# A change to a kernel

A Trainium2 kernel in raw Bass. Each change is traced through the code before it is run; then its result is given, and at the end why.

## The inputs

From the reference program:

~~~python
D_MODEL = 1024
BATCH = 1
SEQ = 512
DEPTH = 2
MEM_LEN = 256
ROPE_THETA = 10000.0
EPS = 1e-6
Q_BLOCK = 128
MAX_POS_OFFSET = 4096
DIFF_HEADS = 8
DIFF_HEAD_DIM = 64
DIFF_V_DIM = 2 * DIFF_HEAD_DIM
DIFF_QK_W = DIFF_HEADS * 2 * DIFF_HEAD_DIM
DIFF_V_W = DIFF_HEADS * DIFF_V_DIM
MLA_HEADS = 8
MLA_Q_LORA = 384
MLA_KV_LORA = 256
MLA_NOPE_DIM = 64
MLA_ROPE_DIM = 32
MLA_V_DIM = 64
MLA_QK_DIM = MLA_NOPE_DIM + MLA_ROPE_DIM
MLA_V_W = MLA_HEADS * MLA_V_DIM
CROSS_HEADS = 4
CROSS_HEAD_DIM = 128
CROSS_W = CROSS_HEADS * CROSS_HEAD_DIM
N_BRANCHES = 3
D_FF = 4 * D_MODEL
IN_SIZES = (DIFF_QK_W, DIFF_QK_W, DIFF_V_W, MLA_Q_LORA, MLA_KV_LORA + MLA_ROPE_DIM, CROSS_W, N_BRANCHES * D_MODEL)
IN_WIDTH = sum(IN_SIZES)
DEPTH_2 = 1
SSM_INNER = D_MODEL
SSM_HEAD_DIM = 64
SSM_HEADS = SSM_INNER // SSM_HEAD_DIM
SSM_GROUPS = 2
SSM_STATE = 128
SSM_CONV = 5
SSM_CHUNK = 128
SSM_CONV_DIM = SSM_INNER + 2 * SSM_GROUPS * SSM_STATE
RWKV_DIM = D_MODEL // 2
RWKV_HEAD_DIM = 64
def setup_inputs(seed=0):
    out = dict(first_inputs(seed))
    for name, value in second_inputs(seed + 1).items():
        if name != "x":
            out[name + "_2"] = value
    return out
def setup_inputs(seed=0):
    import zlib
    import numpy as np
    out = dict(_drawn_inputs(seed))
    spreads = {}
    factors = {'g_mix': 4.432,
     'b_gate': 8.0,
     'diff_q_gain': 8.0,
     'diff_k_gain': 7.803,
     'diff_lambda': 3.395,
     'diff_out_gain': 7.355,
     'mla_qa_gain': 8.0,
     'mla_kva_gain': 8.0,
     'mla_q_gain': 8.0,
     'mla_k_gain': 8.0,
     'mem_gain': 8.0,
     'cross_q_gain': 8.0,
     'cross_k_gain': 8.0,
     'g_mlp': 2.686,
     'ssm_conv_b_2': 14.863,
     'ssm_d_2': 46.119,
     'ssm_norm_w_2': 17.463,
     'rwkv_w_up_2': 3.852,
     'rwkv_a0_2': 4.105,
     'rwkv_a_up_2': 6.58,
     'rwkv_k_k_2': 183.653,
     'rwkv_k_a_2': 3.062,
     'rwkv_ln_w_2': 35.291,
     'rwkv_ln_b_2': 64.0,
     'hgrn_norm_w_2': 32.038,
     'ssm_dt_bias_2': 22.16,
     'ssm_a_log_2': 23.888,
     'rwkv_r_k_2': 7.155,
     'norm2_w_2': 8.0}
    for name, (base, spread) in spreads.items():
        noise = np.random.default_rng([zlib.crc32(name.encode()), seed]).standard_normal(out[name].shape)
        drawn = base * np.exp(spread * noise) if base else spread * noise
        out[name] = __import__('jax').numpy.asarray(drawn.astype(out[name].dtype))
    for name, factor in factors.items():
        out[name] = (out[name] * factor).astype(out[name].dtype)
    return out
~~~

## The kernel

This version passes the check below. Parts that the changes do not touch are left out, as marked.

~~~python
import math
import numpy as np
import concourse.bass as bass
from concourse import mybir
F32 = mybir.dt.float32
F32R = mybir.dt.float32r
I32 = mybir.dt.int32
U32 = mybir.dt.uint32
ALU = mybir.AluOpType
ACT = mybir.ActivationFunctionType
AX = mybir.AxisListType
P = 128
# ... lines 13 to 15 left out
KD = D // P
NT = S // P
# ... lines 18 to 35 left out
RC = 64
# ... lines 37 to 61 left out
class Lane:
    def __init__(self, c, name, engine):
        self.c, self.name, self.e = c, name, engine
        self.told, self.seen, self.end = {}, {}, None
# ... lines 66 to 86 left out
        self.end = (sem, value)
        return sem, 1
    def step(self):
        self.told["step"] = self.told.get("step", 0) + 1
        self.end = (self.c.semaphore(f"{self.name}_step"), self.told["step"])
# ... lines 92 to 99 left out
def all_at(name):
    return [("pe at", name), ("act at", name), ("dve at", name)]
class Chip:
# ... lines 103 to 118 left out
        self.turns = dict.fromkeys(self.rings, 0)
        self.slots = {}
        self.stream = Stream(self)
    def semaphore(self, name):
# ... lines 123 to 170 left out
class Plan:
    def __init__(self):
        self.origin, self.now, self.entries = 0, 0, []
    def begin(self):
        self.origin, self.now = self.origin + self.now, 0
# ... lines 176 to 179 left out
    def at(self, stage, times, later=0):
        times = [self.origin + time for time in times]
        self.entries.append((times, stage, later if isinstance(later, list) else [later] * len(times)))
    def beside(self, stage, start, end, later=0):
        self.at(stage, (start + 0.5 + i * (end - start) / stage.n for i in range(stage.n)), later)
    def alone(self, stage):
        self.beside(stage, self.now - 0.9, self.now - 0.8)
# ... lines 187 to 197 left out
    def __init__(self, c, name):
        self.c, self.name = c, name
# ... lines 200 to 204 left out
    def act(self):
        return self.stamp(self.c.ac)
    def dve(self):
        return self.stamp(self.c.ve)
class Stream:
    def __init__(self, c):
        self.c = c
        self.loads, self.units, self.issued = [], [], 0
        self.at = {"act": 0, "dve": 0}
        self.next, self.holder = 0, [None] * BLOCKS
# ... lines 215 to 220 left out
        before = [self.holder[b] for b in mine if self.holder[b] is not None]
        self.loads.append((src, k, n, self.next * 1024, max(before, default=-1)))
        self.next = (self.next + blocks) % BLOCKS
        first = len(self.units)
# ... lines 225 to 228 left out
    def features(self, src):
        k, n, units = src.shape[0] // P, src.shape[1], []
        each = min(n, 1024 // (k * P) * P)
        for at in range(0, n, each):
# ... lines 233 to 241 left out
        _, k, n, at, _ = self.loads[load]
# ... lines 243 to 276 left out
class Tokens(Stage):
    def __init__(self, c, tag, xT, chunks, src, sink, ready=(), tiles=NT, ring="gemm", together=NT, tile_ready=lambda t: ()):
        self.c, self.tag, self.xT, self.chunks, self.sink, self.ready, self.tiles = c, tag, xT, chunks, sink, ready, tiles
        self.ring, self.cols, self.tile_ready = ring, src.shape[1], tile_ready
# ... lines 281 to 288 left out
    def pe(self):
# ... lines 290 to 294 left out
        for n, u, t, first, final in self.steps():
# ... lines 296 to 308 left out
            for j in range(part):
                k = k0[u] + j
                last = k == self.chunks - 1
# ... lines 312 to 322 left out
    def ahead(self, n, u):
        last = self.units[-1]
# ... lines 325 to 331 left out
    def sp(self):
        for n, u, t, first, final in self.steps():
            if first and (n == len(self.passes) - 1 or u == self.units[0]):
                self.c.stream.sp(u)
            if final:
                self.sink.sp(t)
# ... lines 338 to 354 stand in the diff
class Sink:
    def act(self, f, key, got):
        pass
    def dve(self, f, key, got):
        pass
    def sp(self, f):
        pass
class Features(Stage):
    def __init__(self, c, tag, xT, chunks, src, sink, ready=(), first=0, ring="gemm", late=None):
        self.ring = ring
# ... lines 365 to 372 left out
    def steps(self):
        for cols, each, ready in self.parts:
            for f, u in self.units:
                for k in range(0, self.chunks, each):
                    final = k + each == self.chunks
# ... lines 378 to 381 left out
        for f, u, cols, ready, chunks, first, final, done in self.steps():
# ... lines 383 to 396 left out
        for f, u, _, _, _, first, _, done in self.steps():
# ... lines 398 to 403 left out
        for f, u, _, _, _, first, _, done in self.steps():
# ... lines 405 to 410 left out
        for f, u, _, _, _, first, _, done in self.steps():
# ... lines 412 to 417 left out
    def __init__(self, c, dst, free=(), by="both"):
        self.c, self.dst, self.free, self.by = c, dst, free, by
# ... lines 420 to 437 left out
    def __init__(self, c, dst, after):
        self.c, self.dst, self.after = c, dst, after
    def dve(self, t, key, got):
        ve, dst = self.c.ve, self.dst(t)
        ve.wait_ge("filled", *key)
        ve.wait_all(self.after(t))
        ve.e.tensor_tensor(dst, dst, got, ALU.add).then_inc(*ve.frees(*key))
# ... lines 445 to 447 left out
    def __init__(self, c, tag, n, src, out, ready=(), free=(), scale=None, pair=False, ring="work",
                 by="both"):
        self.c, self.tag, self.n, self.src, self.out = c, tag, n, src, out
        self.ready, self.free, self.scale, self.pair, self.ring, self.by = ready, free, scale, pair, ring, by
# ... lines 452 to 461 left out
        at = 0
# ... lines 463 to 503 left out
    def act(self):
        for j in range(self.n):
            self.act_one(j)
            yield
    def dve(self):
        for j in range(self.n):
            self.dve_one(j)
            yield
    def done(self):
        return [("emptied", self.tag, j) for j in range(self.n)]
class Root:
    def __init__(self, c, tag, sums, n, eps=EPS, bank=None, halves=None):
        self.c, self.tag, self.sums, self.n, self.eps, self.bank, self.halves = c, tag, sums, n, eps, bank, halves
# ... lines 517 to 542 left out
class Norm(Stage):
    def __init__(self, c, tag, x, x_ready, gain, gain_ready, xT, xn, sums, free, tiles=NT, ring="work", squared=False, eps=EPS):
        self.c, self.tag, self.x, self.x_ready = c, tag, x, x_ready
        self.xn, self.sums, self.free, self.tiles = xn, sums, free, tiles
        self.squared = squared
        self.root = Root(c, tag, sums[:, 0:tiles], D, eps)
        self.turn = Turn(c, tag, KD, lambda k: [xn[:, t, k * P:(k + 1) * P] for t in range(tiles)],
                         lambda k: tuple(part[k][:, 0:tiles * P] for part in xT),
                         ready=[("row_normed", tag, t) for t in range(tiles)], free=[*free, *gain_ready],
                         scale=lambda k: gain[:, k:k + 1], pair=True, ring=ring)
# ... lines 553 to 557 left out
    def act(self):
# ... lines 559 to 561 left out
        for t in [] if self.squared else range(self.tiles):
            ac.wait_all(self.x_ready(t))
# ... lines 564 to 574 left out
    def dve(self):
# ... lines 576 to 579 left out
        for t in range(0, self.tiles, 2):
            ve.wait_all(self.x_ready(t))
            ve.e.tensor_scalar(self.xn[:, t, :], self.x[:, t, :], self.sums[:, t:t + 1], None,
                               ALU.mult).then_inc(*ve.tell("row_normed_dve", self.tag, t))
            self.c.values[("row_normed", self.tag, t)] = ve.end
        yield
# ... lines 586 to 595 stand in the diff
    IN_PAIRS = [(kind, t) for n in (0, 2) for kind, t in (("first", n), ("second", n), ("first", n + 1), ("second", n + 1), ("turn", n), ("turn", n + 1))]
    n = len(ORDER)
    def __init__(self, c, tag, x_ready, gain, gain_in, dumps, xg, free, cells_free, store=None, ring="work", pairs=False):
        self.order, self.together = (self.IN_PAIRS, 2) if pairs else (self.ORDER, 1)
        self.c, self.tag, self.x_ready, self.gain, self.gain_in = c, tag, x_ready, gain, gain_in
        self.dumps, self.xg, self.free, self.cells_free, self.store, self.ring = dumps, xg, free, cells_free, store, ring
        self.sums = [c.tile_sums[:, h * NT:(h + 1) * NT] for h in range(2)]
        self.roots = {t: Root(c, f"{tag} {t}", self.sums[0][:, t:t + self.together], D, halves=[x[:, t:t + self.together] for x in self.sums])
                      for t in range(0, NT, self.together)}
    def halves(self, x):
# ... lines 606 to 610 left out
    def sp(self):
        for kind, t in self.order:
            if kind == "second" and self.store:
                for h in range(2):
                    self.c.sp.wait_all(self.x_ready(t, h))
                name = f"x_stored {t}"
                self.c.sp.e.dma_start(self.store(t), self.c.x[:, t, :]).then_inc(*self.c.sp.tell(name, self.tag, by=16))
# ... lines 618 to 620 left out
        for kind, t in self.order:
# ... lines 622 to 630 left out
    def act(self):
        c, ac = self.c, self.c.ac
        ac.wait_all(self.cells_free)
        for kind, t in self.order:
            if kind != "turn":
                h = ("first", "second").index(kind)
                ac.wait_all(self.x_ready(t, h))
# ... lines 638 to 647 left out
    def dve(self):
        c, ve = self.c, self.c.ve
        ve.wait_all(self.cells_free)
        for kind, t in self.order:
            if kind != "turn":
                h = ("first", "second").index(kind)
                x, gain, xg = (self.halves(y)[h] for y in (c.x[:, t, :], self.gain, self.xg[:, t, :]))
                ve.wait_all(self.gain_in)
                ve.wait_all(self.x_ready(t, h))
                ve.e.tensor_tensor(xg, x, gain, ALU.mult).then_inc(*ve.tell("gained", self.tag, t, h))
                if kind == "second" and t % self.together == self.together - 1:
# ... lines 659 to 662 left out
                    for j in some:
                        for g in range(2):
                            xg = self.halves(self.xg[:, j, :])[g]
                            ve.wait_ge("gained", self.tag, j, g)
                            ve.e.tensor_scalar(xg, xg, self.sums[0][:, j:j + 1], None, ALU.mult).then_inc(*ve.tell("scaled", self.tag, j, g))
# ... lines 668 to 674 left out
    def done(self, t=None):
        return [("emptied", self.tag, j, g) for j in (range(NT) if t is None else (t,)) for g in range(2)]
# ... lines 677 to 679 left out
class FinalNorm(Stage):
    n = NT
    def __init__(self, c, x_ready, gain, gain_in, dumps, out):
        self.c, self.x_ready, self.gain, self.gain_in, self.dumps, self.out = c, x_ready, gain, gain_in, dumps, out
        self.sums = [c.tile_sums[:, h * NT:(h + 1) * NT] for h in range(2)]
        self.roots = [Root(c, f"final {t}", self.sums[0][:, t:t + 1], D, halves=[x[:, t:t + 1] for x in self.sums]) for t in range(NT)]
    def act(self):
        c, ac = self.c, self.c.ac
        for t in range(NT):
            for h in range(2):
                ac.wait_all(self.x_ready(t, h))
# ... lines 691 to 695 left out
    def dve(self):
        c, ve = self.c, self.c.ve
        ve.wait_all(self.gain_in)
        for t in range(NT):
            ve.wait_ge("final_squares", t, 1)
            self.roots[t].dve()
            for h in range(2):
                ve.wait_all(self.x_ready(t, h))
            ve.e.scalar_tensor_tensor(c.x[:, t, :], c.x[:, t, :], self.sums[0][:, t:t + 1], self.gain, ALU.mult, ALU.mult).then_inc(*ve.tell("final", t))
            yield
    def sp(self):
        sp = self.c.sp
        for t in range(NT):
            sp.wait_ge("final", t)
# ... lines 710 to 712 left out
    def __init__(self, c, tag, x, heads, dim, sums, ready, free, angles=None, before=None):
        self.c, self.tag, self.x, self.heads, self.dim, self.ready, self.free = c, tag, x, heads, dim, ready, free
        self.angles, self.before = angles, before
# ... lines 716 to 770 left out
    def done(self):
        return [("rotated" if self.angles else "head_normed", self.tag, t) for t in range(self.tiles)]
# ... lines 773 to 783 left out
    def __init__(self, c, tag, src, dst, angles, ready, free):
        self.c, self.tag, self.src, self.dst, self.angles, self.ready, self.free = c, tag, src, dst, angles, ready, free
# ... lines 786 to 793 left out
    def done(self):
        return [("shared_key", self.tag, NT - 1)]
class LatentNorm(Stage):
    def __init__(self, c, tag, x, width, sums, ready, free):
        self.c, self.tag, self.x, self.width, self.sums, self.ready, self.free = c, tag, x, width, sums, ready, free
        self.root = Root(c, tag, sums, width)
        self.n = 2 * NT + 1
# ... lines 801 to 823 left out
    def done(self):
        return [("latent_normed", self.tag, t) for t in range(NT)]
class Attention(Stage):
    def __init__(self, c, tag, units, out, ready, free):
        self.c, self.tag, self.units, self.out, self.ready, self.free = c, tag, units, out, ready, free
        self.n = len(units) + 4
# ... lines 830 to 909 left out
    def done(self):
        return [("emptied", self.tag, "values", m) for m in range(max(0, len(self.units) - 4), len(self.units))]
class DifferenceAttention(Stage):
    def __init__(self, c, tag, units, out, minus_lambda, ready, free):
        self.c, self.tag, self.units, self.out, self.minus_lambda, self.ready, self.free = c, tag, units, out, minus_lambda, ready, free
        self.n = len(units) + 4
# ... lines 916 to 1009 left out
    def done(self):
        return [("emptied", self.tag, "values", m) for m in range(max(0, len(self.units) - 4), len(self.units))]
class GateSink(Sink):
    def __init__(self, c, tag, half_bias, left, free):
        self.c, self.tag, self.half_bias, self.left, self.free = c, tag, half_bias, left, free
# ... lines 1015 to 1025 left out
    def dve(self, f, key, got):
        pass
class MergeSink(Sink):
    def __init__(self, c, tag, gate_tag, merged, adds, tanh, free):
        self.c, self.tag, self.gate_tag, self.merged, self.adds, self.tanh, self.free = c, tag, gate_tag, merged, adds, tanh, free
    def act(self, f, key, got):
        pass
# ... lines 1033 to 1044 left out
            ve.e.tensor_tensor(dst, dst, g, ALU.add).then_inc(*ve.tell("merged", self.tag, f))
# ... lines 1046 to 1060 left out
    def act(self):
        for job in self.jobs:
            yield from job.act()
    def dve(self):
        for job in self.jobs:
            yield from job.dve()
    def done(self):
        return [self.left(f) for f in range(KD)]
class MergedSplit(Stage):
    n = KD
    def __init__(self, c, tag, merged, parts, scale, ready, free):
        self.c, self.tag, self.merged, self.parts, self.scale, self.ready, self.free = c, tag, merged, parts, scale, ready, free
# ... lines 1073 to 1089 left out
    def __init__(self, c, tag, uT, free, gate_free):
        self.c, self.tag, self.uT, self.free, self.gate_free = c, tag, uT, free, gate_free
# ... lines 1092 to 1109 left out
class AddProduct:
    def __init__(self, c, tag, parts, chunks, w, ready, x_before, tile_by_tile=False):
        self.jobs = [Tokens(c, f"{tag} {h}", parts, chunks, w[:, h * 512:(h + 1) * 512],
                            AddOut(c, lambda t, h=h: c.x[:, t, h * 512:(h + 1) * 512], lambda t, h=h: x_before(t, h)), ready=ready,
                            together=1 if tile_by_tile and h else NT)
                     for h in range(2)]
    def x_marks(self, t, h):
# ... lines 1117 to 1121 left out
        before, left = x_before, {0: free, 1: free}
# ... lines 1123 to 1133 left out
        self.x_marks = before
# ... lines 1135 to 1137 left out
    def act(self):
        for job in self.jobs:
            yield from job.act()
    def dve(self):
        for job in self.jobs:
            yield from job.dve()
class KeyValueSink(Sink):
    def __init__(self, c, kh, vh, free):
        self.c, self.kh, self.vh, self.free = c, kh, vh, free
# ... lines 1147 to 1153 left out
    def dve(self, t, key, got):
        pass
class Load(Stage):
    n = 1
    def __init__(self, c, tag, pairs, ready, small=False):
        self.c, self.tag, self.pairs, self.ready, self.small = c, tag, pairs, ready, small
# ... lines 1160 to 1170 left out
class Tables(Stage):
# ... lines 1172 to 1186 left out
    def dve(self):
# ... lines 1188 to 1191 left out
        for n, (name, freq, w, out, shift) in enumerate(self.waves):
            ang, turns = (x[:, 0:NT * w].rearrange("p (t d) -> p t d", t=NT) for x in c.probs[0:2])
# ... lines 1194 to 1198 left out
            ve.e.tensor_scalar(turns, ang, 1.0 / (2 * math.pi), shift, ALU.mult, ALU.add).then_inc(*ve.step())
            ve.settle()
            ve.e.tensor_scalar(turns, turns, 12582912.0, None, ALU.add).then_inc(*ve.step())
            ve.settle()
            ve.e.tensor_scalar(turns, turns, 12582912.0, None, ALU.subtract).then_inc(*ve.step())
            ve.settle()
            ve.e.scalar_tensor_tensor(out, turns, -parts[0], ang, ALU.mult, ALU.add).then_inc(*ve.step())
            for part in parts[1:]:
                ve.settle()
                ve.e.scalar_tensor_tensor(out, turns, -part, out, ALU.mult, ALU.add).then_inc(*ve.step())
# ... lines 1209 to 1219 left out
class Gains(Stage):
    n = 2
    def __init__(self, c, l, layer, ready):
        self.c, self.l, self.layer, self.ready = c, l, layer, ready
# ... lines 1224 to 1229 left out
    def dve(self):
# ... lines 1231 to 1240 left out
        for name, scale in (("diff_out_gain", 1.0 - lam_init), ("b_gate", 0.5), ("mla_q_gain", MQK ** -0.5), ("cross_q_gain", CD ** -0.5)):
            gain = layer.G[name]
            ve.e.tensor_scalar(gain, gain, scale, None, ALU.mult).then_inc(*ve.step())
# ... lines 1244 to 1258 left out
    first = c.places["S"][0]
    return c.wide_cells(first, 2), [c.cell(first + 2), c.cell(first + 4)]
class Layer1:
    def __init__(self, c, l, plan, start, x_marks, hT_free, norm_times):
# ... lines 1263 to 1265 left out
        at = 0
# ... lines 1267 to 1282 left out
        first = at
# ... lines 1284 to 1290 left out
        G = self.G
# ... lines 1292 to 1297 left out
        P_ = plan
# ... lines 1299 to 1304 left out
        if l == 0:
            tables = Tables(c, ((self.cos_d, self.sin_d), (self.cos_r, self.sin_r)), [("in", "positions")])
# ... lines 1307 to 1315 left out
        def section(name, dst, col, n, free, ring="gemm 2"):
            return Tokens(c, tag(name), c.hT, KD, w[:, col:col + n], CopyOut(c, lambda t: dst[t][:, 0:n], free, by="act"),
                          ring=ring, together=2, tile_ready=norm.done)
        def turn(name, x, n, dim, out, ready, free, scale=None, tiles=NT, pair=False):
            return Turn(c, tag(name), n, lambda h: [x[t][:, h * dim:(h + 1) * dim] for t in range(tiles)], out,
                        ready=ready, free=free, scale=scale, pair=pair, ring="turn", by="act")
        pair_out = lambda parts: (lambda h: tuple(part[h] for part in parts))
        cq, ckv = plain(X[0:4]), plain(X[4:8])
# ... lines 1324 to 1330 stand in the diff
        cq_norm = LatentNorm(c, tag("cq norm"), lambda t: cq[t][:, 0:MQ], MQ, sums(NT), cq_job.done, start)
        P_.beside(cq_norm, 19, 28, 0.5)
        cqT, ckvT = two_parts(M[0:3], M[3:6]), two_parts(M[6:8], S[0:2])
# ... lines 1334 to 1344 left out
                        tiles=NM, ring="turn")
# ... lines 1346 to 1351 left out
        def prep(name, j, x, job, free):
# ... lines 1353 to 1411 left out
        norms, turns = [], []
        qhT, khT = plain(B), plain(E)
        free = kk_norm.done()
        for name, x, before, jobs, xT, gain, xT_free in (("qh", qh, query_part, qb_jobs, qhT, "mla_q_gain", attnA.done()),
                                                         ("kh", kh, key_part, kvb_jobs, khT, "mla_k_gain", attnA.done())):
# ... lines 1417 to 1450 left out
        merged = plain(C)
# ... lines 1452 to 1466 left out
        oA_norm, oA_turn = out_half(0, oA, attnA, kB_norm.done(), [*mla.done(), *turns[3].done()])
# ... lines 1468 to 1481 left out
        xo_turn = turn("xo turn", xo, 4, P, pair_out(xo4), cross.done(), mla_out.done(), pair=True)
        P_.beside(xo_turn, 284.5, 292)
        cross_out = GatedBranch(c, tag("cross out"), xo4, 4, xo_turn.done(), gates(2), bias(2), i["w_cross_o"][l], merged, True, diff_out.done())
# ... lines 1485 to 1488 left out
        split = MergedSplit(c, tag("merged"), merged, parts, 0.5, lambda k: [cross_out.done()[k]], diff_out.done())
        P_.at(split, (P_.now - 48 + 16 * (k // 2) + 2 * (k % 2) + 9.7 for k in range(KD)))
        out = AddProduct(c, tag("out"), parts, KD, i["w_out"][l], lambda k: [("merged_low", tag("merged"), k)], lambda t, h: [("in", tag("x"))], True)
        P_.products(*out.jobs)
        mlp_gain = Load(c, tag("g_mlp"), [(norm_cells[0], i["g_mlp"][l].partition_broadcast(P))], xo_turn.done())
# ... lines 1494 to 1500 stand in the diff
            return [Features(c, group_tag, c.hT, KD, i["w_mlp1"][l][:, (8 * g + f) * P:(8 * g + f + 2) * P], sink, ready=ready, first=f,
                             late=None if g or f else mlp_norm) for f in range(0, n, 2)]
        mlp = Mlp(c, tag("mlp"), FF1 // P, hidden, i["w_mlp2"][l], out.x_marks, (two_parts(E, C), two_parts(M, B)),
                  [*cross_out.done(), ("filled", tag("out 1"), NT - 1), *[("merged_low", tag("merged"), k) for k in range(KD)]])
        P_.products(*mlp.jobs)
        P_.at(Stamp(c, f"{l} end"), (P_.now - 0.45,))
        self.x_marks, self.hT_free = mlp.x_marks, [("filled", tag(f"mlp {FF1 // D - 1}"), KD - 1)]
# ... lines 1508 to 1510 left out
        i, small, at = c.i, c.small, 0
# ... lines 1512 to 1531 left out
        first, self.v = at, {}
# ... lines 1533 to 1592 left out
class Staging:
    def __init__(self, c, cells, free):
        self.c, self.cells, self.free, self.slots, self.order = c, cells, free, {}, []
# ... lines 1596 to 1603 left out
    def store(self, dst, *key):
# ... lines 1605 to 1610 left out
    def __init__(self, c, tag, tiles, staging, dst, how):
        self.c, self.tag, self.staging, self.dst, self.how = c, tag, staging, dst, how
        for f in tiles:
            staging.take(tag, f)
# ... lines 1615 to 1635 left out
    def __init__(self, c, tag, pairs, ready):
        self.c, self.tag, self.pairs, self.ready = c, tag, pairs, ready
# ... lines 1638 to 1644 left out
class HeadRoots:
    def __init__(self, c, tag, squares, squared, heads, ones, sums, turned, n, eps, ring, free, chosen, fetched):
        self.c, self.tag, self.squares, self.squared, self.heads, self.ones = c, tag, squares, squared, heads, ones
        self.sums, self.turned, self.ring, self.free, self.chosen, self.fetched = sums, turned, ring, free, chosen, fetched
        self.root = Root(c, tag, sums, n, eps, bank=(tag, "sums"))
        self.all = 4 * heads
# ... lines 1651 to 1679 left out
    def spread(self, f):
        return self.c.slots[(self.tag, "spread", f)]
# ... lines 1682 to 1697 left out
        self.c, self.k, self.bT, self.cT, self.free = c, k, bT, cT, free
# ... lines 1699 to 1701 left out
        self.turn = Turn(c, "conv turn", 10, lambda f: [self.dst(f)[:, t * P:(t + 1) * P] for t in range(NT)],
                         lambda f: xs[:, :, f * P:(f + 1) * P] if f < 8 else b[:, :, f % 2, :], free=free)
# ... lines 1704 to 1756 left out
    def done(self):
        return [*self.turn.done(), ("conv_done", 10), ("conv_done", 11)]
class ConvolutionTurn(Stage):
    def __init__(self, conv):
        self.conv, self.n = conv, 10
# ... lines 1762 to 1768 left out
    def __init__(self, conv):
        self.conv = conv
    def act(self):
        self.conv.act_tanh(11)
        self.conv.turn.act_one(9)
        yield
    def dve(self):
        self.conv.dve_product(11)
        self.conv.turn.dve_one(9)
        yield
class DtOut(Sink):
    def __init__(self, c, dst, bias, free):
        self.c, self.dst, self.bias, self.free = c, dst, bias, free
    def dve(self, t, key, got):
        ve = self.c.ve
        ve.wait_ge("filled", *key)
        ve.wait_all(self.free)
        ve.e.tensor_tensor(self.dst(t), got, self.bias, ALU.add).then_inc(*ve.frees(*key))
class StateSpace(Stage):
# ... lines 1788 to 1863 left out
    def order(self, d, n):
# ... lines 1865 to 2014 left out
    def act(self):
        yield
        for n in range(NT):
            yield from rounds(self.chunk_act(0, n), self.chunk_act(1, n))
        self.c.ac.stamp("ssm scan")
# ... lines 2020 to 2028 left out
    def __init__(self, ssm):
        self.pe, self.act, self.dve = ssm.steps_pe, ssm.steps_act, ssm.steps_dve
class ShiftOut(Sink):
    def __init__(self, c, k, staging, dst, free):
        self.c, self.k, self.staging, self.dst, self.free = c, k, staging, dst, free
        self.pad = [x[:, 0:S + 2] for x in c.temps]
        for f in range(14):
            staging.take("shift", f)
# ... lines 2037 to 2060 left out
class DeltaRule(Stage):
    CHUNKS = S // RC
    SHARED = {"low": ("low, w", 0, False), "w": ("low, w", 1, True), "bu": ("bu, rb", 0, False), "rb": ("bu, rb", 1, True),
# ... lines 2064 to 2338 left out
class DeltaPrep(Stage):
    n = 12
    def __init__(self, c, k, rule, low, a_up, w_up, squares, more, mask, turned, chosen, fetched, free):
        self.c, self.k, self.rule, self.low, self.a_up, self.w_up, self.mask = c, k, rule, low, a_up, w_up, mask
        self.squares, self.more, self.fetched, self.free = squares, more, fetched, free
        self.roots = HeadRoots(c, "key length", squares, lambda f: [("key_squares", f)], 2, k.block64[:, ::RC], c.sums[:, 32:64], turned, 1, 1e-12,
                               "scans", free, chosen, fetched)
# ... lines 2346 to 2390 left out
    def dve(self):
        c, ve, k, rule = self.c, self.c.ve, self.k, self.rule
# ... lines 2393 to 2425 left out
class DeltaNorm(Stage):
    n = 12
    def __init__(self, c, k, rule, gd, gu, t0, t1, turned, chosen, parts, fetched, free):
        self.c, self.k, self.rule, self.gd, self.gu, self.t0, self.t1, self.parts = c, k, rule, gd, gu, t0, t1, parts
        self.fetched, self.free = fetched, free
        self.roots = HeadRoots(c, "head variance", t1, lambda f: [("head_squares2", f)], 2, k.block64[:, ::RC], c.sums[:, 32:64], turned, RC, LN_EPS,
                               "scans", free, chosen, fetched)
    def pe(self):
        c, pe, rule = self.c, self.c.pe, self.rule
# ... lines 2435 to 2458 left out
    def act(self):
        c, ac, rule = self.c, self.c.ac, self.rule
# ... lines 2461 to 2475 left out
    def dve(self):
        c, ve, k, rule = self.c, self.c.ve, self.k, self.rule
# ... lines 2478 to 2515 left out
class GatedRecurrence(Stage):
# ... lines 2517 to 2537 left out
    def level(self, n):
        d, lev = self.levels[n]
        size = 1 << lev
        late, early = (1, 0) if d == 0 else (0, 1)
# ... lines 2542 to 2556 left out
    def scores_pool(self):
# ... lines 2558 to 2560 left out
        for n in range(len(self.levels)):
            d, lev, size, e_, late, early = self.level(n)
# ... lines 2563 to 2587 left out
    def scores_dve(self):
# ... lines 2589 to 2613 left out
        def score(n):
            d, lev, size, e_, late, early = self.level(n)
# ... lines 2616 to 2636 left out
    def order(self, d, n):
# ... lines 2638 to 2692 left out
    def scan_dve(self, d):
        c, ve, u = self.c, self.c.ve, self.own[d]
        s3, w, at = self.heads(u["S"]), self.heads(u["w"]), 0 if d else P - 1
        for n in range(NT):
            t = self.order(d, n)
            tok = slice(t * P, (t + 1) * P)
            if n < NT - 1:
                end = t * P + at
# ... lines 2701 to 2714 left out
            if d == 0 or n:
                got = self.heads(c.slots[("hgrn y", d, n)][:, :])
                ve.wait_ge("filled", "hgrn y", d, n)
                if (d, n) in ((0, 2), (1, 2), (1, 3)):
                    ve.wait_ge("emptied", "hgrn y", 1 - d, NT - 1 - n)
                    ve.e.tensor_tensor(self.o[:, :, tok], self.o[:, :, tok], got, ALU.add).then_inc(*ve.frees("hgrn y", d, n))
                else:
                    ve.e.tensor_copy(self.o[:, :, tok], got).then_inc(*ve.frees("hgrn y", d, n))
            yield
            if n < NT - 1:
                if n:
                    ve.wait_ge("filled", "hgrn y", d, n)
                    ve.e.tensor_tensor(s3, s3, u["dec"][:, :, t:t + 1].broadcast_to([P, HH, P]), ALU.mult).then_inc(*ve.step())
                    ve.settle()
                ve.wait_ge("filled", "hgrn state", d, n)
                if n:
                    ve.e.tensor_tensor(u["S"], u["S"], c.slots[("hgrn state", d, n)][:, :], ALU.add).then_inc(*ve.frees("hgrn state", d, n))
                else:
                    ve.e.tensor_copy(u["S"], c.slots[("hgrn state", d, n)][:, :]).then_inc(*ve.frees("hgrn state", d, n))
# ... lines 2734 to 2739 left out
    def act(self):
        yield from self.scores_act()
        self.c.ac.wait_all(self.scan_free)
        yield from rounds(self.scan_act(0), self.scan_act(1))
        self.c.ac.stamp("hgrn scan")
# ... lines 2745 to 2750 left out
class RecurrenceNorm(Stage):
    n = 10
    def __init__(self, c, k, rule, g, squares, turned, chosen, parts, g_in, free):
        self.c, self.k, self.rule, self.g, self.squares, self.parts, self.g_in, self.free = c, k, rule, g, squares, parts, g_in, free
        self.roots = HeadRoots(c, "hgrn norm", squares, lambda h: [("hgrn_squares", h)], 1, k.ones[:, 0:1], c.sums[:, 32:48], turned, P, EPS,
                               "scans", free, chosen, g_in)
# ... lines 2757 to 2767 left out
    def act(self):
# ... lines 2769 to 2773 left out
        for h in range(HH):
# ... lines 2775 to 2777 left out
            ac.e.activation(self.parts[0][h], self.rule.o[:, h, :], ACT.Copy).then_inc(*ac.tell("hgrn_high", h))
        yield
        yield
    def dve(self):
# ... lines 2782 to 2789 left out
        ve.wait_all(self.g_in)
        for h in range(HH):
            y = o[:, h, :]
            ve.wait_ge("filled", "hgrn norm", "spread", h)
            ve.e.tensor_tensor(y, y, self.roots.spread(h)[:, :], ALU.mult).then_inc(*ve.frees("hgrn norm", "spread", h))
# ... lines 2795 to 2803 left out
    def __init__(self, c, tag, gate_free):
        self.c, self.tag, self.gate_free = c, tag, gate_free
# ... lines 2806 to 2813 left out
    def dve(self, f, key, got):
        ve, g = self.c.ve, self.c.gate[f % 2]
        ve.wait_ge("swish", self.tag, f)
        ve.e.tensor_tensor(g, g, got, ALU.mult).then_inc(*ve.frees(*key))
class SwishUp(Sink):
    def __init__(self, c, tag, gate_tag, uT, free):
        self.c, self.tag, self.gate_tag, self.uT, self.free = c, tag, gate_tag, uT, free
# ... lines 2821 to 2834 left out
class MergeOut(Sink):
    def __init__(self, c, tag, cells, gates, merged, adds, free):
        self.c, self.tag, self.cells, self.gates, self.merged, self.adds, self.free = c, tag, cells, gates, merged, adds, free
        self.fetched = 0
# ... lines 2839 to 2854 left out
    def dve(self, f, key, got):
# ... lines 2856 to 2860 left out
        if self.adds:
            ve.wait_ge("emptied", *key)
            ve.e.tensor_tensor(dst, dst, g, ALU.add).then_inc(*ve.tell("merged", self.tag, f))
class GateHere(Sink):
    def __init__(self, c, merge):
        self.c, self.merge = c, merge
# ... lines 2867 to 2877 left out
    def __init__(self, merge):
        self.merge = merge
# ... lines 2880 to 2884 left out
    def __init__(self, c, y, z, src, sums, fetched, free):
        self.c, self.y, self.z, self.src, self.sums, self.fetched, self.free = c, y, z, src, sums, fetched, free
# ... lines 2887 to 2911 left out
def spread(start, end, n):
    return [start + 0.5 + i * (end - start) / n for i in range(n)]
class Block2:
    def __init__(self, c, plan, start, x_marks, hT_free, norm_times, out):
        self.c = c
        i, w = c.i, c.i["w_in_2"][0]
        A, B, C, E, M, X, Z = (c.places[name] for name in "ABCEMXS")
# ... lines 2919 to 2923 left out
        vectors_in = [("vectors2_in",)]
        norm_cells = wide_norm_cells(c)
        gain_load = Load(c, "norm1_w_2", [(norm_cells[0], i["norm1_w_2"][0].partition_broadcast(P))], hT_free)
        plan.at(gain_load, (norm_times[0] - 1,))
        norm = TileNorm(c, "norm 2", x_marks, norm_cells[0], [("in", "norm1_w_2")], *norm_cells[1:], tokens(A[0]), hT_free, hT_free,
                        lambda t: c.x_home(2)[:, t, :])
        plan.at(norm, norm_times)
        plan.at(k, (0.6, 3.1, 14))
        normed, x_gone = norm.done(), norm.x_gone()
# ... lines 2933 to 2939 stand in the diff
        shift = ShiftOut(c, k, staging, lambda f: c.kept["shift"][f * P:(f + 1) * P, :], ssm.conv.done())
        plan.products(*(Features(c, "shift", c.hT, KD, w[:, C_RW + f * P:C_RW + (f + 2) * P], shift, ready=normed, first=f, ring=ring)
# ... lines 2942 to 2954 left out
        rule = DeltaRule(c, k, [("pe at", "rwkv ready"), ("act at", "rwkv ready"), ("dve at", "rwkv ready")])
# ... lines 2956 to 2961 left out
        plan.at(ups, (plan.now - 1.4,))
        rkv = Fetch(c, "rkv", [(rule.key, rows("shift", 4, 4)), (rule.r, rows("shift", 0, 4)), (rule.v, rows("shift", 8, 4))],
# ... lines 2964 to 2971 stand in the diff
        scans_end = plan.now
        scanned = all_at("rwkv scan")
# ... lines 2974 to 2991 left out
        merged = [c.cell(n) for n in B]
# ... lines 2993 to 3015 left out
        plan.at(FirstGates(merge_s), (plan.now - 2.8,))
        y_done = plan.now
        plan.products(*jobs_s)
        out_s = [merge_s.left(f) for f in range(KD)]
# ... lines 3020 to 3034 stand in the diff
        plan.at(x_in, (plan.now - 1.2,))
        begin = plan.now
        plan.products(*jobs_h)
        parts = c.two_parts("E", "A")
        split = MergedSplit(c, "merged 2", merged, parts, 0.5, lambda f: [merge_h.left(f)], [*all_at("hgrn scan"), ("hgrn_y", HH - 1)])
        plan.at(split, (begin + 6 * (f // 2) + 2.12 * (f % 2) + 1.9 for f in range(KD)))
        self.out = AddProduct(c, "out 2", parts, KD, i["w_out_2"][0], lambda f: [("merged_low", "merged 2", f)], lambda t, h: [("in", "x in 2")], True)
        plan.products(*self.out.jobs)
        made = [("filled", "out 2 1", NT - 1)]
        merged_all = [merge_h.left(f) for f in range(KD)]
        ffn_gain = Load(c, "norm2_w_2", [(norm_cells[0], i["norm2_w_2"][0].partition_broadcast(P))], [*all_at("hgrn scan"), *merged_all])
# ... lines 3046 to 3052 stand in the diff
            gates, ups, jobs = SwishGate(c, tag, gate_free), SwishUp(c, tag, f"{tag} gate", uT, free), []
            for f in range(0, n, 2):
                at = (8 * g + f) * P
                jobs.append(Features(c, f"{tag} gate", c.hT, KD, up[:, at:at + 2 * P], gates, ready=ready, first=f, late=None if g or f else ffn_norm))
# ... lines 3057 to 3062 left out
        final = FinalNorm(c, self.ffn.x_marks, c.temps[1], [("in", "final_norm_w_2")], c.p, out)
# ... lines 3064 to 3066 left out
class Program:
    def __init__(self, c, out):
        self.c = c
        self.plan = plan = Plan()
        both = lambda t, h: [("x_in", t), ("identity_in",)]
# ... lines 3072 to 3083 stand in the diff
        c, ac = self.c, self.c.ac
        ac.e.dma_start(c.x[:, 0, :], c.x_home(0)[:, 0, :]).then_inc(*ac.tell("x_in0", by=16))
        ac.e.dma_start(c.ident[:, :], c.i["identity"]).then_inc(*ac.tell("identity_in", by=16))
        for t in range(1, NT):
            ac.e.dma_start(c.x[:, t, :], c.x_home(0)[:, t, :]).then_inc(*ac.tell(f"x_in{t}", by=16))
# ... lines 3089 to 3092 left out
    def dve(self):
        self.plan.run(lambda stage: stage.dve())
# ... lines 3095 to 3197 left out
~~~

## The check

Each version is built for the chip and then run in the instruction-level simulator with its race detector on. The run must end, and the outputs must be finite and agree with the reference within bounds. A version can fail by a data race, a semaphore race, a deadlock, NaN or inf, wrong values, a read of memory that it has not written, or a refusal by the build. The simulator fills memory that was never written with NaN and refuses most reads of bytes that still belong to an earlier tile.

## Change 1, to the kernel above

~~~diff
--- before.py
+++ after.py
@@ -338,17 +338,21 @@
             yield
     def act(self):
         for n, u, t, first, final in self.steps():
-            if first:
+            if first and not final:
                 self.c.stream.act(self.ahead(n, u))
             if final:
                 self.sink.act(t, (self.tag, t), self.c.slots[(self.tag, t)][:, 0:self.cols])
+            if first and final:
+                self.c.stream.act(self.ahead(n, u))
             yield
     def dve(self):
         for n, u, t, first, final in self.steps():
-            if first:
+            if first and not final:
                 self.c.stream.dve(self.ahead(n, u))
             if final:
                 self.sink.dve(t, (self.tag, t), self.c.slots[(self.tag, t)][:, 0:self.cols])
+            if first and final:
+                self.c.stream.dve(self.ahead(n, u))
             yield
     def done(self, t=None):
         return [("emptied", self.tag, j) for j in (range(self.tiles) if t is None else (t,))]
@@ -586,10 +590,10 @@
         yield from self.turn.dve()
     def done(self):
         return self.turn.done()
-def tile_times(start, each, last):
+def tile_times(start, each, last, third=-0.3):
     end = start + each * NT
-    return [{"first": start + each * (t + 1) - 1.4, "second": start + each * (t + 1) - 0.4,
-             "turn": last if t == NT - 1 else min(start + each * (t + 2), end) - 0.3}[kind] for kind, t in TileNorm.ORDER]
+    turns = [*(start + each * (t + 2) - 0.3 for t in range(NT - 2)), end + third, last]
+    return [{"first": start + each * (t + 1) - 1.4, "second": start + each * (t + 1) - 0.4, "turn": turns[t]}[kind] for kind, t in TileNorm.ORDER]
 class TileNorm(Stage):
     ORDER = [("first", 0), ("second", 0), ("first", 1), ("second", 1), ("turn", 0), ("first", 2), ("second", 2), ("turn", 1),
              ("first", 3), ("second", 3), ("turn", 2), ("turn", 3)]
@@ -1324,7 +1328,7 @@
         cq_job, ckv_job = section("cq", cq, C_CQ, MQ, x_gone), section("ckv", ckv, C_CKV, MKV + MR, x_gone)
         P_.products(cq_job, ckv_job)
         if l == 0:
-            P_.beside(tables, 2.5, 15.5)
+            P_.beside(tables, 5.6, 15.5)
         P_.beside(Gains(c, l, self, vectors_in), 15, 18)
         gains = [("dve at", tag("gains"))]
         angles_r = lambda t: (self.cos_r[:, t, :], self.sin_r[:, t, :])
@@ -1494,7 +1498,7 @@
         P_.at(mlp_gain, (P_.now - 19.5,))
         mlp_norm = TileNorm(c, tag("mlp norm"), out.x_marks, norm_cells[0], [("in", tag("g_mlp"))], *norm_cells[1:], wide(A, NT),
                             cross_out.done(), [*oA_turn.done(), *xo_turn.done()])
-        P_.at(mlp_norm, tile_times(P_.now - 16, 4, P_.now + 6))
+        P_.at(mlp_norm, tile_times(P_.now - 16, 4, P_.now + 6, -1.3))
         ready = mlp_norm.done()
         def hidden(group_tag, g, n, uT, free, gate_free):
             sink = SquaredRelu(c, group_tag, uT, free, gate_free)
@@ -2933,7 +2937,7 @@
         ssm = StateSpace(c, k, w, norm, normed)
         plan.products(ssm.conv.jobs[0], ssm.dt_job, *ssm.conv.jobs[1:])
         plan.beside(Steps(ssm), 30, 42)
-        plan.at(ConvolutionTurn(ssm.conv), (ssm.dt_job.n + 4 * f + 14.9 for f in range(10)))
+        plan.at(ConvolutionTurn(ssm.conv), (ssm.dt_job.n + 4 * f + 15.9 for f in range(10)))
         plan.at(ConvolutionEnd(ssm.conv), (plan.now + 0.4,))
         scan_at = plan.now + 0.5
         staging = Staging(c, [*c.p, *c.gate], [*ssm.conv.done(), ("conv_tanh", 11)])
@@ -2964,8 +2968,8 @@
                     [*all_at("ssm scan"), ("in", "y out")])
         plan.at(rkv, (plan.now - 1.3,))
         prep = DeltaPrep(c, k, rule, low, a_up, w_up, squares, more, mask, turned, chosen, [("in", "ups"), ("in", "rkv")], [*all_at("ssm scan"), *x_gone])
-        plan.beside(prep, plan.now + 5.5, plan.now + 12, 3.44)
-        plan.beside(rule, plan.now + 18, plan.now + 63.37, 1.02)
+        plan.at(prep, [*spread(plan.now + 7.5, plan.now + 12, 8), *spread(plan.now + 12, plan.now + 18, 4)], 3.44)
+        plan.beside(rule, plan.now + 22, plan.now + 63.37, 1.02)
         plan.products(*kept_features("hgrn f", C_HG + 4 * P, 8, "sigmoid"))
         plan.products(*kept_features("hgrn q", C_HG, 4, "copy"))
         plan.products(kept_tokens("hgrn v", "hgrn v", C_HG + 3 * HD, 0, "copy"))
@@ -3020,15 +3024,15 @@
         hgrn = self.hgrn = GatedRecurrence(c, k, q, vt, key, cum, four(C[0]), four(C[4]), four(Z[0]), c.cell(C[7]),
                                            [c.cell(n) for n in X[0:3]], [("in", name) for name in ("hgrn f in", "levels", "hgrn qv")], normed_r,
                                            [*gates_kept, *y_norm.done()])
+        scan_done = plan.now - 12
         plan.at(hgrn, [*spread(scans_end + 19, y_done - 1, hgrn.n - 3 * NT),
-                       *spread(y_done - 0.38, plan.now + 1 - 2.5, 3 * NT)], 4)
-        plan.now += 2
+                       *spread(y_done - 0.38, scan_done - 4.5, 3 * NT)], 4)
         g, chosen = q, c.cell(X[3])
         g_in = Fetch(c, "hgrn g in", [(g, rows("hgrn g", 0, 4)), (chosen[0:4, :], i["heads_128"])], [("scan_queries", 1), *y_norm.done()])
-        plan.at(g_in, (plan.now - 2,))
+        plan.at(g_in, (scan_done - 3,))
         parts_h = tuple([c.cell(n, True) for n in M[h * 4:h * 4 + 4]] for h in range(2))
         hgrn_norm = RecurrenceNorm(c, k, hgrn, g, hgrn.P_, c.gate[1], chosen, parts_h, [("in", "hgrn g in")], all_at("hgrn scan"))
-        plan.alone(hgrn_norm)
+        plan.at(hgrn_norm, (scan_done + n for n in (0.6, 3.1, 5.1, 6.2, 7.4, 8.6, 9.8, 10.5, 11, 11.5)), [0, -0.1, 0, -0.2, -1.3, -2.4, -3.5, 0, 0, 0])
         merge_h, jobs_h = branch("hgrn out", parts_h, HH, [("hgrn_low", h) for h in range(HH)], i["w_branch_hgrn_2"][0], "gates 16", True, out_s)
         plan.at(FirstGates(merge_h), (plan.now - 1.62,))
         x_in = Fetch(c, "x in 2", [(c.x, c.x_home(2))], [*y_norm.done(), *all_at("hgrn scan"), ("filled", "hgrn norm", "spread", HH - 1)])
@@ -3046,7 +3050,7 @@
         plan.at(ffn_gain, (plan.now - 20,))
         ffn_norm = TileNorm(c, "ffn norm", self.out.x_marks, norm_cells[0], [("in", "norm2_w_2")], *norm_cells[1:], tokens(M[0]),
                             [("merged_low", "merged 2", KD - 1)], [*all_at("hgrn scan"), *merged_all, ("filled", "hgrn out", KD - 1)])
-        plan.at(ffn_norm, tile_times(plan.now - 16, 4, plan.now + 0))
+        plan.at(ffn_norm, tile_times(plan.now - 16, 4, plan.now + 6, -1.3))
         up = i["ffn_w_in_2"][0]
         ready = ffn_norm.done()
         def hidden(tag, g, n, uT, free, gate_free):
@@ -3072,12 +3076,12 @@
         start, hT_free, x_marks = [], [("identity_in",)], both
         for l in range(DEPTH):
             plan.begin()
-            times = (tile_times(-16, 4, 4.8),) if l else ([-0.99, -0.98, -0.97, -0.96, 0.01, 0.02, 0.03, 0.04, 0.05, 0.06, 7.4, 7.5],
+            times = (tile_times(-16, 4, 4.8),) if l else ([-0.99, -0.98, -0.97, -0.96, 0.01, 0.02, 0.03, 0.04, 0.05, 0.06, 5.8, 5.9],
                                                           [0, 0, 0, 0, -1, -1, 0, 0, 0, 0, 0, 0])
             layer = Layer1(c, l, plan, start, x_marks, hT_free, times)
             start, hT_free, x_marks = all_at(f"{l} end"), layer.hT_free, layer.x_marks
         plan.begin()
-        self.block2 = Block2(c, plan, start, x_marks, hT_free, tile_times(-16, 4, 7), out[0])
+        self.block2 = Block2(c, plan, start, x_marks, hT_free, tile_times(-16, 4, 7, -1.3), out[0])
     def pe(self):
         self.plan.run(lambda stage: stage.pe(), tensor=True)
     def act(self):
~~~

### Trace

1. Hunks in order.
 - `Tokens.act/dve`: when `first and final`, the weight conversion `stream.act/dve(self.ahead(n, u))` moves after the sink's evacuation. It touches stream blocks and PSUM slot `(tag, t)`.
 - `tile_times`: the turn times become a list, with a new argument `third`. It touches the position of `TileNorm` steps only.
 - Tables: start moves from 2.5 to 5.6.
 - MLP norm: `third` = -1.3.
 - `ConvolutionTurn`: 14.9 becomes 15.9.
 - `prep` and `rule`: later times.
 - The recurrence: the scan ends earlier, `g_in` is earlier, and the norm is spread over the tail of `jobs_s`. It touches `c.gate[1]`, `c.sums[:, 32:48]`, the M cells and `q`.
 - FFN norm: last turn +6, third -1.3.
 - Layer 0 norm: last two turns at 5.8 and 5.9. Block 2 norm: third -1.3.

2. `Tokens`. Does the sink now wait for a product that needs the conversion placed after it? The sink waits `filled (tag, t)`, made by the product of unit u. The moved call converts `self.ahead(n, u)`, and its name and `last = self.units[-1]` point to units after u. Unit u itself was therefore converted at an earlier step. The conversion waits for its block's previous holder, and evacuating a slot first cannot delay that read. The body of `ahead` is left out. On the printed lines no cycle arises. Both branches together call the stream exactly once per `first`, so no conversion is lost or doubled.

3. `tile_times` with real numbers. NT = 512/128 = 4. For `each` = 4, let end = start + 16.
 - first: start+2.6, 6.6, 10.6, 14.6.
 - second: start+3.6, 7.6, 11.6, 15.6.
 - The turn list has 2 + 1 + 1 = 4 entries: start+7.7, start+11.7, end+third, last.
 - With third = -0.3, turn 2 is at start+15.7. In `ORDER` the final entries are first 3 (14.6), second 3 (15.6), turn 2 (15.7), turn 3 (last). These ascend, as in the old code.
 - With third = -1.3, turn 2 is at start+14.7. `ORDER` is unchanged, so the list reads 14.6, 15.6, 14.7, last. It no longer ascends.

4. What does a descending entry do? `Plan.at` stores `(times, stage, later)`, and the stages are generators whose `act` and `dve` loop `for kind, t in self.order` with one step per entry. A generator cannot run turn 2 before second 3. If `Plan.run` orders all entries by time and advances the stage at each, the advances fall at 14.6, 14.7 and 15.6. The generator then does first 3 at 14.6, second 3 at 14.7 and turn 2 at 15.6. The body of `run` is left out, so a merge that respects each stage's own order is also possible. That merge would leave second 3 at 15.6.

5. Where is the producer for second 3? For the MLP norm, `x_ready` is `out.x_marks`. `AddProduct` makes two jobs of 512 columns. Half 1 has `together=1` because `tile_by_tile and h`. Eight chunks of 512 columns in units of 1024 columns-by-chunk give four units, and over four tiles that is 16 steps, matching `P_.now - 16` and `each` = 4. Tile 3 of half 1 takes steps start+12 to start+15, and its final step is start+15. That products sit on whole numbers agrees with `alone` at `now - 0.9` and the end stamp at `now - 0.45`, both just after the step at now - 1. The body of `products` is left out.

6. The DVE queue under step 4's first reading. At start+14.7 the norm emits `ve.wait_all(self.x_ready(t, h))` for t = 3, h = 1. The add that makes that half ready is `ve.e.tensor_tensor(dst, dst, got, ALU.add).then_inc(*ve.frees(*key))` in `AddOut.dve`. It is emitted at start+15, behind the wait and on the same engine. The Trainium skill's PSUM page states that the VectorE queue is strict FIFO, so the wait can never be met by an instruction behind it. ScalarE also waits for the same half. TensorE may finish tile 3, but nobody evacuates it. That is a hang. With -0.3, second 3 stayed at start+15.6, after the add.

7. The same list is used at the FFN norm (`plan.now - 16`, `self.out.x_marks`, again an `AddProduct` with `True`) and at the block 2 norm. The layer 1 norm keeps -0.3. The first site met is the MLP norm of layer 0.

8. Layer 0 norm: the times are 12 long and end in 5.8, 5.9. They still ascend after 0.06. Its x loads come from DMA. Closed for ordering on the printed lines. Tables starting at 5.6 is a later position for the same instructions. The angles are used by later rotations, whose waits are left out.

9. `prep`: `spread(..., 8)` plus `spread(..., 4)` is 12 entries, equal to `DeltaPrep.n = 12`. First group: now+8 up to now+11.94. Second group: now+12.5 up to now+17. Ascending. `rule` starts at now+22, after prep's 17 + 3.44 = 20.44 on TensorE. That order holds.

10. `hgrn`: the entries number `hgrn.n - 12` plus 12, so the count holds. The scan ends by scan_done - 4, or scan_done with the delay of 4, before the norm's first 0.6. `g_in` stays 1.5 after the scan's nominal end, as before, and waits `("scan_queries", 1)` before overwriting `q`.

11. `hgrn_norm`: ten times for `n = 10`. With the offsets, TensorE gets 0.6, 3.0, 5.1, 6.0, 6.1, 6.2, 6.3, 10.5, 11, 11.5, ascending. It now overlaps `jobs_s`. Its free list is `all_at("hgrn scan")`, so use of `c.gate[1]` or the M cells by those jobs would be a race. The cells given to `merge_s` and its parts are left out, so this stays open. `x in 2` waits for the last `spread` fill.

12. Weighing. The counts and lists fit. The place that does not is `third = -1.3` against an unchanged `ORDER`: second 3 is pulled ahead of the DVE add it waits for, and DVE waits for itself. This would hold on every schedule and be met before the recurrence overlap. It would be defused only if `Plan.run` keeps each stage's own order in another way. The overlap race is second. The forecast is a deadlock.

Verdict before the run: it deadlocks (chance of passing: 42 in 100).

### Result

The version deadlocked.

~~~text
DeadlockException: Deadlock detected!
simulate(): machine quiescent with 6 timeline(s) still parked — deadlock:
  Core 0: DVE waits for ACT, ACT waits for DVE.
  Core 0: DVE is stuck at I-28258 (TensorTensor, kernel.py:661): bank3_freed (Sem103) is 29 and must be >= 30. ACT I-23311 (Activation, kernel.py:981) would add 1, but comes 303 instructions after I-22748, where ACT is stuck; 124 more instructions would add to it.
  Core 0: ACT is stuck at I-22748 (EventSemaphore, just before kernel.py:644): bank3_freed (Sem103) is 29 and must be >= 30. DVE I-28285 (TensorTensor, kernel.py:448) would add 1, but comes 14 instructions after I-28258, where DVE is stuck; 124 more instructions would add to it.
  Core 0: PL is stuck at I-34211 (EventSemaphore, just before kernel.py:2574): dve_cumulated (Sem196) is 0 and must be >= 8. DVE I-33012 (TensorScalarPtr, kernel.py:2611) would add 1, but comes 2685 instructions after I-28258, where DVE is stuck; 7 more instructions would add to it.
  Core 0: SP is stuck at I-34480 (DMACopy, kernel.py:274): pe_filled (Sem108) is 467 and must be >= 470. PE I-3813 (Matmult, kernel.py:632) would add 1, but comes 41 instructions after I-3770, where PE is stuck; 1464 more instructions would add to it.
  Core 0: PE is stuck at I-3770 (EventSemaphore, just before kernel.py:393): bank4_freed (Sem104) is 31 and must be >= 32. ACT I-23315 (Activation, kernel.py:981) would add 1, but comes 305 instructions after I-22748, where ACT is stuck; 172 more instructions would add to it.
~~~

## Trying a fix

Steps 4 and 6 found it: advances 14.6, 14.7, 15.6 put "second" 3 ahead of the add at start+15. DVE I-28258 (line 661, the "gained" product) waits for bank3_freed 30, has 29; the add I-28285 (line 448) stands 14 instructions behind. ACT I-22748 waits likewise.

~~~diff
--- before.py
+++ after.py
@@ -597,5 +597,5 @@
 class TileNorm(Stage):
     ORDER = [("first", 0), ("second", 0), ("first", 1), ("second", 1), ("turn", 0), ("first", 2), ("second", 2), ("turn", 1),
-             ("first", 3), ("second", 3), ("turn", 2), ("turn", 3)]
+             ("first", 3), ("turn", 2), ("second", 3), ("turn", 3)]
     IN_PAIRS = [(kind, t) for n in (0, 2) for kind, t in (("first", n), ("second", n), ("first", n + 1), ("second", n + 1), ("turn", n), ("turn", n + 1))]
     n = len(ORDER)
~~~

With -1.3 the times now ascend: first 3 at 14.6, turn 2 at 14.7, second 3 at 15.6, after the add. Turn 2 needs only tile 2. At layer 1, where third is -0.3, sorted advances give turn 2 at 15.6 and second 3 at 15.7, also safe. The new risks are a PSUM slot for the transposes while tile 3 is accumulating, and the step 11 overlap on c.gate[1] or the M cells, which this deadlock would have hidden. Chance of passing: 72 in 100.

The patched version passed the check.

The pass bears out the cause and clears the PSUM slot and overlap risks for this check; nothing was run on a chip. The patch cures the fault and keeps every -1.3. Since `ORDER` is shared, it also moves layer 1's turn 2 ahead of second 3. There the list now reads 14.6, 15.7, 15.6; its "sorted advances" rest on the left-out body of `Plan.run`. A default between -1.4 and -0.4 would make it ascend.

## Why change 1 failed

The deciding rule is in the printed generators: `act` and `dve` walk `self.order`, so an advance runs the next step there, whatever kind its time was computed for. The original kernel's `min(..., end) - 0.3` protected these lines: it put turn 2 at 15.7, after second 3. A chip would hang too (not run): the Trainium skill's PSUM page makes the VectorE and ScalarE queues strict FIFO.

The trace in hindsight. The trace's forecast of a deadlock was right, by the real cause; steps 3, 4 and 6 decided it. Step 4's reading of `Plan.run` and step 5's product positions rested on left-out lines; the message fits both.

Three positions forget the 0.5 that `beside` adds:
- Step 5, "`alone` at `now - 0.9`": with n = 1 the entry is at now-0.4.
- Step 8, "Tables starting at 5.6": the first entry is at 6.1.
- Step 9, "`rule` starts at now+22": the first entry is at now+22.5.

None changes the finding. The overlap that step 11 suspected stands unchanged in the patched version, which passed with the race detector on.

To carry over. When a change moves the planned times of a stage whose generator walks a fixed order, list times beside that order and check they still ascend. If not, look for a wait pulled ahead of its own producer on the same in-order engine.
